# A change to a kernel

A Trainium2 kernel in raw Bass. Each change is traced through the code before it is run; then its result is given, and at the end why.

## The inputs

From the reference program:

~~~python
D_MODEL = 1024
BATCH = 1
SEQ = 1024
DEPTH = 1
DEC_BATCH = 1
DEC_SEQ = 64
PAST_LEN = 512
CHUNK = 64
HEAD_DIM = 64
A_HEADS = 8
A_KV = 2
IDX_HEADS = 4
IDX_DIM = 64
TOPK_MAX = 256
Q_BLOCK = 128
B_HEADS = 8
B_KV = 2
WINDOW = 128
W_CHUNKS = WINDOW // CHUNK
A_WIDTH = A_HEADS * HEAD_DIM
B_WIDTH = B_HEADS * HEAD_DIM
N_BUCKETS = 32
MAX_DISTANCE = 1024
EPS = 1e-6
NEG = -1e30
COL_NAMES = ('a_q', 'a_k', 'a_v', 'a_z', 'i_q', 'i_k', 'i_w', 'b_q', 'b_k', 'b_v', 'b_z', 'g_a', 'g_b')
COL_SIZES = (A_WIDTH, A_KV * HEAD_DIM, A_KV * HEAD_DIM, A_WIDTH, IDX_HEADS * IDX_DIM, IDX_DIM, IDX_HEADS,
             B_WIDTH, B_KV * HEAD_DIM, B_KV * HEAD_DIM, B_WIDTH, D_MODEL, D_MODEL)
IN_WIDTH = sum(COL_SIZES)
kernel_name = 'hybrid_dsa_swa_stream_step'
_drawn_inputs = setup_inputs
def setup_inputs(seed: int = 0) -> dict:
    key = jax.random.key(seed)
    ks = jax.random.split(key, 22)
    f32 = jnp.float32
    def nrm(k, shape, s=1.0):
        return s * jax.random.normal(k, shape, f32)
    wc = min(WINDOW, PAST_LEN)
    return {
        'x_prompt': nrm(ks[0], (BATCH, SEQ, D_MODEL)),
        'x_sample': nrm(ks[1], (DEC_BATCH, DEC_SEQ, D_MODEL)),
        'cache_a_k': nrm(ks[2], (DEPTH, DEC_BATCH, PAST_LEN, A_KV, HEAD_DIM)),
        'cache_a_v': nrm(ks[3], (DEPTH, DEC_BATCH, PAST_LEN, A_KV, HEAD_DIM)),
        'cache_a_ik': nrm(ks[4], (DEPTH, DEC_BATCH, PAST_LEN, IDX_DIM)),
        'cache_b_k': nrm(ks[5], (DEPTH, DEC_BATCH, wc, B_KV, HEAD_DIM)),
        'cache_b_v': nrm(ks[6], (DEPTH, DEC_BATCH, wc, B_KV, HEAD_DIM)),
        'c_prompt': nrm(ks[7], (BATCH, D_MODEL)),
        'c_sample': nrm(ks[8], (DEC_BATCH, D_MODEL)),
        'norm_g': 1.0 + nrm(ks[9], (DEPTH, D_MODEL), 0.05),
        'w_ada': nrm(ks[10], (DEPTH, D_MODEL, 3 * D_MODEL), 0.5 * D_MODEL ** -0.5),
        'b_ada': nrm(ks[11], (DEPTH, 3 * D_MODEL), 0.01),
        'w_in': nrm(ks[12], (DEPTH, D_MODEL, IN_WIDTH), D_MODEL ** -0.5),
        'a_q_norm': 1.0 + nrm(ks[13], (DEPTH, HEAD_DIM), 0.05),
        'a_k_norm': 1.0 + nrm(ks[14], (DEPTH, HEAD_DIM), 0.05),
        'b_q_norm': 1.0 + nrm(ks[15], (DEPTH, HEAD_DIM), 0.05),
        'b_k_norm': 1.0 + nrm(ks[16], (DEPTH, HEAD_DIM), 0.05),
        'b_sinks': nrm(ks[17], (DEPTH, B_HEADS)),
        'rel_bias': nrm(ks[18], (N_BUCKETS, A_HEADS + B_HEADS), 0.5),
        'w_oa': nrm(ks[19], (DEPTH, A_WIDTH, D_MODEL), A_WIDTH ** -0.5),
        'w_ob': nrm(ks[20], (DEPTH, B_WIDTH, D_MODEL), B_WIDTH ** -0.5),
        'w_out': nrm(ks[21], (DEPTH, D_MODEL, D_MODEL), D_MODEL ** -0.5),
    }
def setup_inputs(seed=0):
    import zlib
    import numpy as np
    out = dict(_drawn_inputs(seed))
    spreads = {}
    factors = {'cache_a_k': 5.068,
     'cache_a_v': 3.998,
     'cache_a_ik': 4.492,
     'b_ada': 4.099,
     'a_q_norm': 8.0,
     'b_q_norm': 43.38,
     'b_sinks': 64.0,
     'rel_bias': 6.302}
    for name, (base, spread) in spreads.items():
        noise = np.random.default_rng([zlib.crc32(name.encode()), seed]).standard_normal(out[name].shape)
        drawn = base * np.exp(spread * noise) if base else spread * noise
        out[name] = jnp.asarray(drawn.astype(out[name].dtype))
    for name, factor in factors.items():
        out[name] = (out[name] * factor).astype(out[name].dtype)
    return out
~~~

## The kernel

This version passes the check below. Parts that the changes do not touch are left out, as marked.

~~~python
import concourse.bass as bass
from concourse import mybir
from contextlib import ExitStack
F32 = mybir.dt.float32
F32R = mybir.dt.float32r
BF16 = mybir.dt.bfloat16
I32 = mybir.dt.int32
ALU = mybir.AluOpType
ACT = mybir.ActivationFunctionType
AX = mybir.AxisListType
D = 1024
KD = D // 128
SEQ, DEC, PAST, WIN = 1024, 64, 512, 128
TOK = SEQ + DEC
NT = SEQ // 128 + 1
SAMPLE = NT - 1
HD = 64
CHUNK = 64
IDX_W = 4 * HD + HD + 4
NAT_W = 1536
CW = 512
GROUPS = [(0, 384), (384, 384), (768, 320)]
NEG_BIG = 1e30
TAKEN = -3.0e38
KSEL, KSEL_S = 256, (PAST + DEC) // 4
BIAS_L = 1151
EPS = 1e-6
SBUF0 = 16512
def rows_of(t):
    return DEC if t == SAMPLE else 128
def keys_of(t):
    return PAST + DEC if t == SAMPLE else 128 * (t + 1)
def keys_b(t):
    return WIN + DEC if t == SAMPLE else (128 if t == 0 else 256)
def build_program(nc, t):
    ctx = ExitStack()
    with ctx:
        def at(name, shape, dt, offset):
            return nc.alloc_sbuf_tensor_at(name, shape, dt, offset=SBUF0 + offset)
        def sem(name):
            return ctx.enter_context(nc.semaphore(name))
        PS = ctx.enter_context(nc.psum_tensor("PS", [128, 8, 512], F32))
        def bank(b):
            return PS[:, b, :]
        HH = at("HH", [128, KD, TOK], F32R, 0)
        HL = at("HL", [128, KD, TOK], F32R, 34816)
        WB = 69632
        WH = [at(f"WH{i}", [128, KD, CW], F32R, WB + 32768 * i) for i in range(2)]
        WL = [at(f"WL{i}", [128, KD, CW], F32R, WB + 32768 * i + 16384) for i in range(2)]
        RAW = at("RAW", [128, 4, CW], F32, WB + 65536)
        XB = WB + 65536 + 8192
        XT = at("XT", [128, KD, TOK], F32, XB)
        IQT = at("IQT", [128, 4, TOK], F32R, XB)
        IKT = at("IKT", [128, 2, SEQ], F32R, XB + 17408)
        IKTS = at("IKTS", [128, 2, PAST + DEC], F32R, XB + 25600)
        STG2 = at("STG2", [128, 2, CW], F32, XB + 30208)
        STG = at("STG", [128, 3, CW], F32, XB)
        ZS = at("ZS", [128, 2, 384], F32, XB + 6144)
        ZC = at("ZC", [128, 2, 384], F32, XB + 9216)
        MASK = at("MASK", [128, 5184], BF16, XB + 24448)
        SCB = XB + 34816
        SC = at("SC", [128, 4800], F32, SCB)
        SM = SCB + 19200
        XNAT = [at(f"XN{i}", [128, D], F32, WB + 4096 * i) for i in range(8)] + \
               [at("XN8", [128, D], F32, 61440)]
        WADA = [at(f"WADA{k}", [128, 3 * D], F32, 12288 * k) for k in range(5)] + \
               [at(f"WADA{k}", [128, 3 * D], F32, WB + 32768 + 12288 * (k - 5)) for k in (5, 6)] + \
               [at("WADA7", [128, 3 * D], F32, SCB)]
        ONEH = at("ONEH", [32, BIAS_L], F32, WB + 32768 + 24576)
        BV = at("BV", [16, BIAS_L], F32, SCB + 12288)
        SQJ = at("SQJ", [128, D], F32, 65536)
        MROW = at("MROW", [2, 2 * D], F32, 61440)
        MROWG = at("MROWG", [2, D], F32, WB + 32768 + 24576)
        off = [SM]
        def small(name, shape, dt=F32):
            n = 1
            for s in shape[1:]:
                n *= s
            n *= 2 if dt == BF16 else 4
            h = at(name, shape, dt, off[0])
            off[0] += (n + 31) // 32 * 32
            return h
        IDF = small("IDF", [128, 128])
        IDR = small("IDR", [128, 128], F32R)
        IDB = small("IDB", [128, 128], BF16)
        GAM = small("GAM", [128, 4, HD])
        SINK = small("SINK", [128, 8])
        NSINK = small("NSINK", [128, 8])
        CS = small("CS", [128, KD, 2])
        CG = small("CG", [128, KD, 2])
        CSIL = small("CSIL", [128, KD, 2])
        NG = small("NG", [128, KD])
        BADA = small("BADA", [128, 24])
        RELB = small("RELB", [32, 16])
        MOD = small("MOD", [128, 24, 2])
        SCL = small("SCL", [128, KD, 2])
        SS = small("SS", [128, NT])
        RV = small("RV", [128, NT])
        RI = small("RI", [128, NT], I32)
        RT = small("RT", [128, NT])
        RY = small("RY", [128, NT])
        IW = small("IW", [128, NT, 4])
        GROW = small("GROW", [16, 128])
        M8 = small("M8", [128, 2, 8])
        NM = small("NM", [128, 2, 8])
        DEN = small("DEN", [128, 2, 8])
        ES = small("ES", [128, 2, 8])
        SD = small("SD", [128, 8])
        RDEN = small("RDEN", [128, 8])
        IN2 = [at(f"IN{i}", [128, 6, 2, HD], F32R, off[0] + 3072 * i) for i in range(2)]
        NIDX = at("NIDX", [128, 2, IDX_W], F32, off[0] + 6144)
        CIK = at("CIK", [128, 4, HD], F32, off[0] + 6144 + 2624)
        SSQ = at("SSQ", [128, NT * 20], F32, off[0] + 9792)
        RVQ = at("RVQ", [128, NT * 20], F32, off[0])
        RIQ = at("RIQ", [128, NT * 20], I32, off[0] + 768)
        RTQ = at("RTQ", [128, NT * 20], F32, off[0] + 1536)
        RYQ = at("RYQ", [128, NT * 20], F32, XB + 23552)
        assert SBUF0 + off[0] + 9792 + 720 <= 229344, off[0]
        BTA = at("BTA", [128, 8, 1024], F32, 0)
        BTB = at("BTB", [128, 8, 256], F32, 32768)
        KTA = at("KTA", [128, 2, 2, SEQ], F32R, 40960)
        KTAS = at("KTAS", [128, 2, 2, PAST + DEC], F32R, 57344)
        QKV = at("QKV", [128, 2, NAT_W], F32, WB)
        QS = at("QS", [128, 16, 2, HD], F32R, WB + 12288)
        KS = at("KS", [128, 4, 4, HD], F32R, WB + 20480)
        QT = [at("QT0", [128, 16, 128], F32R, WB + 24576), at("QT1", [128, 16, 128], F32R, WB + 65536)]
        BT0 = at("BT0", [128, 8, 128], F32, WB + 65536)
        VA0 = at("VA0", [128, 128], F32, SCB + 18432)
        KTB = at("KTB", [128, 2, 2, SEQ], F32R, 102400)
        KTBS = at("KTBS", [128, 2, 2, WIN + DEC], F32R, 118784)
        VA = at("VA", [128, 8, 128], F32, 121856)
        VAS = at("VAS", [128, 5, 128], F32, 125952)
        VB = at("VB", [128, 8, 128], F32, 128512)
        VBS = at("VBS", [128, 2, 128], F32, 132608)
        XNB = at("XNB", [128, 20, HD], F32, XB + 6144)
        XG = at("XG", [128, 20, HD], F32, XB + 12288)
        LG = [at("LG0", [128, 1024], F32, XB), at("LG1", [128, 1024], F32, XB + 17408)]
        ATTN = [at("ATTN0", [128, 512], F32, XB + 4096), at("ATTN1", [128, 512], F32, 67584)]
        PB = [at("PB0", [128, 1024], F32, SCB), at("PB1", [128, 1024], F32, SCB + 4096), at("PB2", [128, 1024], F32, off[0] + 4096)]
        ZT = at("ZT", [128, 4, 128], F32, XB + 21504)
        PT = at("PT", [128, 2, 1024], F32, SCB + 8192)
        KSC = at("KSC", [128, 2, 4, HD], F32R, SCB + 16384)
        ATS = at("ATS", [128, 2, 4, 128], F32, off[0])
        CK = at("CK", [128, 5, 128], F32, off[0] + 8192)
        ZH = at("ZH", [128, KD, TOK], F32R, 0)
        ZL = at("ZL", [128, KD, TOK], F32R, 34816)
        MH = at("MH", [128, KD, TOK], F32R, 69632)
        ML = at("ML", [128, KD, TOK], F32R, 104448)
        ZST = [at(f"ZST{g}", [128, KD, GROUPS[g][1]], F32, (WB, WB + 12288, 122880)[g]) for g in range(3)]
        WOH = [at("WOH0", [128, KD, 128], F32R, 135168), at("WOH1", [128, KD, 128], F32R, XB)]
        WOL = [at("WOL0", [128, KD, 128], F32R, 139264), at("WOL1", [128, KD, 128], F32R, XB + 4096)]
        ORAW = at("ORAW", [128, 2, KD, 128], F32, XB + 8192)
        GT = at("GT", [128, 3, 2, 384], F32, XB + 16384)
        TM = at("TM", [128, 2, 3, 384], F32, XB + 25600)
        GATE = at("GATE", [128, 2, D], F32, SCB)
        YW = 256
        NYC = D // YW
        UH = [at("UH0", [128, KD, YW], F32R, SCB + 8192)] + \
             [at(f"UH{i}", [128, KD, YW], F32R, 16384 * (i - 1)) for i in range(1, NYC)]
        UL = [at("UL0", [128, KD, YW], F32R, off[0])] + \
             [at(f"UL{i}", [128, KD, YW], F32R, 16384 * (i - 1) + 8192) for i in range(1, NYC)]
        UQ = [at("UQ0", [128, 2, YW], F32, SCB + 16384), at("UQ1", [128, 2, YW], F32, off[0] + 8192)]
        URAW = [at(f"URAW{i}", [128, KD, YW], F32, XB + 8192 * i) for i in range(2)]
        XR = at("XR", [128, 3, YW], F32, 57344)
        YT = at("YT", [128, 3, YW], F32, 57344 + 3072)
        YO = at("YO", [128, 3, YW], F32, 57344 + 6144)
        snat = nc.dram_tensor("snat", [TOK, NAT_W], F32).ap()
        gz = nc.dram_tensor("gz", [3 * D, TOK], F32).ap()
        attd = nc.dram_tensor("attd", [D, TOK], F32).ap()
        btad = nc.dram_tensor("btad", [128, 8, 1024], F32).ap()
        btbd = nc.dram_tensor("btbd", [128, 8, 256], F32).ap()
        bvd = nc.dram_tensor("bvd", [16, BIAS_L], F32).ap()
        gated = nc.dram_tensor("gated", [2 * KD, 128], F32).ap()
# ... lines 174 to 196 left out
        gated_out = sem("gated_out")
# ... lines 198 to 249 left out
        uq_in = [sem(f"uq_in{i}") for i in range(2)]
# ... lines 251 to 254 left out
        ow_lo = sem("ow_lo")
# ... lines 256 to 259 left out
        m_lo = sem("m_lo")
        gate_in = sem("gate_in")
        uraw_in = [sem(f"uraw_in{i}") for i in range(2)]
        u_hi = sem("u_hi")
        u_lo = sem("u_lo")
# ... lines 265 to 268 left out
        y_out = [sem(f"y_out{i}") for i in range(3)]
        SOFF = {}
        o = 0
        for tt in range(2, NT):
            SOFF[tt] = o
            o += keys_of(tt)
        MOFF = {}
        o = 0
        for tt in range(NT):
            MOFF[tt] = o
            o += keys_of(tt)
        PARTS = [(0, 256), (256, 640), (640, TOK)]
        def tcols(tt):
            return slice(128 * tt, 128 * tt + rows_of(tt))
        CHUNKS = [("idx", 0, IDX_W)]
# ... lines 284 to 286 left out
        NCH = len(CHUNKS)
        PIECES = []
# ... lines 289 to 293 left out
        NP = len(PIECES)
        PEND = [len([1 for c, _, _ in PIECES if c <= e]) for e in range(NCH)]
        ZP = [p for p, (c, j, w) in enumerate(PIECES) if w[0] == "z"]
        NAT0 = 4
        STG_Q = [p - NT for p in range(NP)]
        NST = [len([q for q in STG_Q if q >= 0 and q % 3 == i]) for i in range(3)]
        W_FIRST = 4
        def ibank(i):
            return (0, 1, 4, 5)[i] if i < NAT0 else 0
        def pbank(p):
            return (1, 1, 1, 1, 1, 0, 1, 0, 1)[p] if p < NT else (p - 7) % 4
        ITEMS = NT + PAST // 128
        EARLY_ROUNDS = 8
        SCORED = [tt for tt in range(2, NT)]
        SHEADS = [(tt, h) for tt in SCORED for h in range(4)]
        UNITS = [(tt, br, h) for tt in range(NT) for br in range(2) for h in range(8)]
        NU = len(UNITS)
        OPROJ = [(0, 0), (0, 1), (1, 0), (1, 1), (0, 2), (1, 2)] + [(j, g) for j in range(2, KD) for g in range(3)]
        def unit_keys(u):
            tt, br, _ = UNITS[u]
            return keys_b(tt) if br else keys_of(tt)
        S0, S1 = -23, NU + 9
        TP = {s: [] for s in range(S0, S1)}
# ... lines 317 to 320 left out
        for tt in range(NT):
# ... lines 322 to 330 left out
        TQ = [(s, x) for s in range(S0, S1) for x in TP[s]]
        TIDX = {x: q for q, (_, x) in enumerate(TQ)}
        EARLY_T = 4
        assert all(TQ[n][1] == ("Q", 0, n) for n in range(EARLY_T))
        PREP0 = {16 * (tt - 1): tt for tt in range(NT)}
        CACHE_STEP = {16 * (2 + i): i for i in range(5)}
        LOAD_AT, NORM_AT, SPLIT_AT = -7, -5, 2
        def prep(s, after):
            return PREP0.get(s - after)
        def k_stores(tt):
            return tt + 1 + (tt >= SAMPLE - 1) + (tt >= SAMPLE)
        EV = []
# ... lines 343 to 349 left out
        def evacs(q):
            return EV[:q + 1].count("V"), EV[:q + 1].count("S")
        def wait_evacs(eng, q):
            v, a = evacs(q)
            if v:
                eng.wait_ge(tev_dve, v)
            if a:
                eng.wait_ge(tev_act, a)
        def wait_evac(eng, q):
            eng.wait_ge(tev_dve if EV[q] == "V" else tev_act, evacs(q)[EV[q] == "S"])
        def last_t(u):
            return TIDX[("P", u, (unit_keys(u) + 511) // 512 - 1)]
# ... lines 362 to 399 left out
        def rsqrt_chain(link, out, ss, v, i, tmp, scale):
            link(nc.vector.tensor_scalar(v, ss, scale, EPS, ALU.mult, ALU.add))
            link(nc.vector.tensor_scalar(i, v.bitcast(I32), 1, None, ALU.arith_shift_right))
            link(nc.vector.tensor_scalar(i, i, -1.0, float(0x5F3759DF), ALU.mult, ALU.add))
            for step in range(3):
                y = out if step else i.bitcast(F32)
                link(nc.vector.tensor_tensor(tmp, y, y, ALU.mult))
                link(nc.vector.tensor_tensor(tmp, tmp, v, ALU.mult))
                link(nc.vector.tensor_scalar(tmp, tmp, -0.5, 1.5, ALU.mult, ALU.add))
                link(nc.vector.tensor_tensor(out, y, tmp, ALU.mult))
        w_all_v = t["w_all"].rearrange("(k p) n -> p k n", p=128)
        N_SMALL = 7
        block = ctx.enter_context(nc.Block())
        @block.sync
        def _(sp):
            def raw_load(n):
                c, k = n // KD, n % KD
                if c >= NCH:
                    return
                if n >= 4:
                    sp.wait_ge(lo_done, n - 3)
                _, c0, cw = CHUNKS[c]
                sp.dma_start(RAW[:, n % 4, 0:cw], w_all_v[:, k, c0:c0 + cw]).then_inc(raw_in[n % 4], 16)
            def wada_load(k):
                sp.dma_start(WADA[k][:], t["w_ada"][128 * k:128 * (k + 1), :]).then_inc(wada_in[k], 16)
            def xn_load(tt):
                src = t["x_sample"] if tt == SAMPLE else t["x_prompt"][tcols(tt), :]
                sp.dma_start(XNAT[tt][0:rows_of(tt), :], src).then_inc(x_in[tt], 16)
# ... lines 428 to 521 left out
            def o_load(j):
                if j >= KD:
                    return
                if j >= 2:
                    sp.wait_ge(ow_lo, j - 1)
                sp.dma_start(ORAW[:, j % 2, :, :], wo_v[:, :, 128 * j:128 * (j + 1)]).then_inc(oraw_in[j % 2], 16)
            def z_load(g):
                for i in range(2):
                    sp.wait_ge(att_out[i], 16 * min(3 * (g + 1), NT))
                g0, gn = GROUPS[g]
                sp.dma_start(ZST[g][:], att_v[:, :, g0:g0 + gn]).then_inc(z_in[g], 16)
            def g_load(i):
                j, g = OPROJ[i]
                g0, gn = GROUPS[g]
                for b in range(2):
                    sp.dma_start(GT[:, i % 3, b, 0:gn], gz[D * (1 + b) + 128 * j:D * (1 + b) + 128 * (j + 1), g0:g0 + gn]).then_inc(g_in[i % 3], 16)
            def early_loads():
                sp.wait_ge(qs_lo, NT)
                sp.wait_ge(tr_pe, TIDX[("K", SAMPLE, 1)] + 1)
                sp.wait_ge(k_out, 16 * k_stores(SAMPLE))
                sp.wait_ge(xn4_ready, NT)
                z_load(0)
                z_load(1)
                for j in range(2):
                    o_load(j)
            for s in range(S0, S1):
# ... lines 548 to 555 left out
                if tt is not None and tt >= 2:
                    sp.wait_ge(xg_ready, tt - 1)
                    sp.dma_start(QKV[0:rows_of(tt), tt % 2, :], snat[tcols(tt), :]).then_inc(qkv_in[tt % 2], 16)
                if s % 8 == 0 and 8 <= s < NU + 8:
                    g = s // 8 - 1
                    if g >= 1:
                        wait_evac(sp, TIDX[("A", (g - 1) // 2, (g - 1) % 2)])
                    sp.dma_start(ZT[:, :, 0:rows_of(g // 2)],
                                 gz[512 * (g % 2):512 * (g % 2) + 512, tcols(g // 2)].rearrange("(b p) n -> p b n", p=128)).then_inc(zt_in, 16)
                tt = prep(s, SPLIT_AT)
                if tt is not None:
# ... lines 567 to 583 left out
            for i in range(3 * KD):
# ... lines 585 to 589 left out
                if i == 6:
                    sp.wait_ge(gated_out, 16)
                    for b in range(2):
                        sp.dma_start(GATE[:, b, :], bass.AP(gated.tensor, 128 * b, [[0, 128], [256, KD], [1, 128]])).then_inc(gate_in, 16)
                if g == 2:
                    o_load(j + 2)
                if g == 1 and 2 <= j < 6:
                    q = j - 2
                    if q >= 2:
                        sp.wait_ge(u_lo, 2 * (q - 1))
                    sp.dma_start(UQ[q % 2][:], wout_v[:, 2 * q:2 * q + 2, 0:YW]).then_inc(uq_in[q % 2], 16)
            sp.wait_ge(o_pe, 3 * KD)
            def u_load(c):
                if c >= 3:
                    sp.wait_ge(u_lo, KD * (c - 1))
                sp.dma_start(URAW[c % 2][:], wout_v[:, :, YW * c:YW * (c + 1)]).then_inc(uraw_in[c % 2], 16)
            def x_load(i):
                if i >= NYC * NT:
                    return
                c, tt = i // NT, i % NT
                if i >= 3:
                    sp.wait_ge(y_add, i - 2)
                src = t["x_sample"] if tt == SAMPLE else t["x_prompt"][tcols(tt), :]
                sp.dma_start(XR[0:rows_of(tt), i % 3, :], src[:, YW * c:YW * (c + 1)]).then_inc(xr_in[i % 3], 16)
            for i in range(3):
                x_load(i)
            u_load(1)
            u_load(2)
            for i in range(NYC * NT):
                c, tt = i // NT, i % NT
                if i == NT + 4:
                    u_load(3)
                x_load(i + 3)
                sp.wait_ge(y_add, i + 1)
                dst = t["y_sample"] if tt == SAMPLE else t["y_prompt"][tcols(tt), :]
                sp.dma_start(dst[:, YW * c:YW * (c + 1)], YO[0:rows_of(tt), i % 3, :]).then_inc(y_out[i % 3], 16)
            for i in range(3):
                sp.wait_ge(y_out[i], 16 * NYC * NT // 3)
# ... lines 628 to 631 left out
        def u_low(pool, c):
            for k in range(KD):
                pool.wait_ge(u_hi, KD * c + k + 1)
                nc.gpsimd.tensor_tensor(UL[c][:, k, :], URAW[c % 2][:, k, :], UH[c][:, k, :].bitcast(F32), ALU.subtract).then_inc(u_lo, 1)
        @block.gpsimd
        def _(pool):
            def w_lo(n):
                c, k = n // KD, n % KD
                if c >= NCH:
                    return
                cw = CHUNKS[c][2]
                pool.wait_ge(hi_done, n + 1)
                nc.gpsimd.tensor_tensor(WL[c % 2][:, k, 0:cw], RAW[:, n % 4, 0:cw],
                                        WH[c % 2][:, k, 0:cw].bitcast(F32), ALU.subtract).then_inc(lo_done, 1)
            for n in range(KD):
                w_lo(n)
            pool.wait_ge(mod_pe, 1)
            for n in range(KD, KD + W_FIRST):
                w_lo(n)
            for i in range(ITEMS):
                slot = IN2[i % 2]
                r = rows_of(i) if i < NT else 128
                pool.wait_ge(idx_hi, i + 1)
                if i < NT:
                    nc.gpsimd.tensor_tensor(slot[0:r, 0:4, 1, :], NIDX[0:r, i % 2, 0:256].rearrange("p (h d) -> p h d", h=4),
# ... lines 657 to 668 left out
            for p, (c, j, w) in enumerate(PIECES):
                if c == 1:
                    continue
                if w[0] == "z":
                    z = ZP.index(p)
                    q = STG_Q[p]
                    gn = GROUPS[w[2]][1]
                    pool.wait_ge(piece_ev, p + 1)
                    pool.wait_ge(stg_out[q % 3], 16 * (q // 3))
                    nc.gpsimd.tensor_tensor(STG[:, q % 3, 0:gn], ZS[:, z % 2, 0:gn], ZC[:, z % 2, 0:gn], ALU.mult).then_inc(z_pool, 1)
                if j < KD:
                    w_lo(KD * (c + 1) + j)
            pool.wait_ge(z_pool, len(ZP))
            pool.wait_ge(rms_ready, 1)
            for s in range(S0, S1):
                tt = prep(s, NORM_AT)
                if tt is not None:
                    r = rows_of(tt)
                    q = QKV[0:r, tt % 2, :]
                    pool.wait_ge(qkv_in[tt % 2], 16 * (tt // 2 + 1))
                    for g, (c0, h0, n) in enumerate(((0, 0, 8), (512, 8, 2), (768, 10, 8), (1280, 18, 2))):
                        last = nc.gpsimd.tensor_tensor(
                            XG[0:r, h0:h0 + n, :], q[:, c0:c0 + 64 * n].rearrange("p (h d) -> p h d", h=n),
                            GAM[0:r, g:g + 1, :].broadcast_to([r, n, HD]), ALU.mult)
                    last.then_inc(xg_ready, 1)
                    pool.wait_ge(xg_ready, tt + 1)
                    if tt >= 1:
                        pool.wait_ge(k_out, 16 * k_stores(tt - 1))
                        pool.wait_ge(qs_lo, tt)
                    nc.gpsimd.tensor_tensor(XNB[0:r, :, :], XG[0:r, :, :],
                                            RYQ[0:r, 20 * tt:20 * tt + 20].unsqueeze(2).broadcast_to([r, 20, HD]), ALU.mult).then_inc(xn4_ready, 1)
                tt = prep(s, SPLIT_AT)
                if tt is not None:
                    r = rows_of(tt)
                    pool.wait_ge(qs_hi, tt + 1)
                    for br in range(2):
                        nc.gpsimd.tensor_tensor(QS[0:r, 8 * br:8 * br + 8, 1, :], XNB[0:r, 10 * br:10 * br + 8, :],
# ... lines 706 to 711 left out
                if s in CACHE_STEP:
                    i = CACHE_STEP[s]
                    pool.wait_ge(cache_hi, i + 1)
                    for b in range(2):
                        last = nc.gpsimd.tensor_tensor(KSC[:, :, 2 + b, :], CK[:, i, :].rearrange("p (h d) -> p h d", h=2),
                                                       KSC[:, :, 0, :].bitcast(F32), ALU.subtract)
                    last.then_inc(cache_lo, 1)
            for j in range(2):
                pool.wait_ge(ow_hi, j + 1)
                nc.gpsimd.tensor_tensor(WOL[j % 2][:], ORAW[:, j % 2, :, :], WOH[j % 2][:].bitcast(F32), ALU.subtract).then_inc(ow_lo, 1)
            for i in range(3 * KD):
                j, g = OPROJ[i]
                g0, gn = GROUPS[g]
                pool.wait_ge(m_hi, i + 1)
                nc.gpsimd.tensor_tensor(ML[:, j, g0:g0 + gn], TM[:, i % 2, 2, 0:gn], MH[:, j, g0:g0 + gn].bitcast(F32), ALU.subtract).then_inc(m_lo, 1)
                if g == 2 and j + 2 < KD:
                    pool.wait_ge(ow_hi, j + 3)
                    nc.gpsimd.tensor_tensor(WOL[j % 2][:], ORAW[:, j % 2, :, :], WOH[j % 2][:].bitcast(F32), ALU.subtract).then_inc(ow_lo, 1)
                if g == 1 and 2 <= j < 6:
                    q = j - 2
                    pool.wait_ge(u_hi, 2 * (q + 1))
                    nc.gpsimd.tensor_tensor(UL[0][:, 2 * q:2 * q + 2, :], UQ[q % 2][:], UH[0][:, 2 * q:2 * q + 2, :].bitcast(F32), ALU.subtract).then_inc(u_lo, 2)
            u_low(pool, 1)
            for i in range(NYC * NT):
                c, tt = i // NT, i % NT
                if tt == 4 and c + 2 < NYC:
                    u_low(pool, c + 2)
                r = rows_of(tt)
                pool.wait_ge(y_mul, i + 1)
                pool.wait_ge(xr_in[i % 3], 16 * (i // 3 + 1))
                if i >= 3:
                    pool.wait_ge(y_out[i % 3], 16 * (i // 3))
                nc.gpsimd.tensor_tensor(YO[0:r, i % 3, :], YT[0:r, i % 3, :], XR[0:r, i % 3, :], ALU.add).then_inc(y_add, 1)
        @block.scalar
        def _(act):
            def w_hi(n):
                c, k = n // KD, n % KD
                if c >= NCH:
                    return
                cw = CHUNKS[c][2]
                act.wait_ge(raw_in[n % 4], 16 * (n // 4 + 1))
                if k == 0 and c == 2:
                    act.wait_ge(idx_pe, NT)
                if k == 0 and c >= 3:
                    act.wait_ge(piece_pe, PEND[c - 2])
                nc.scalar.activation(WH[c % 2][:, k, 0:cw], RAW[:, n % 4, 0:cw], ACT.Copy).then_inc(hi_done, 1)
            act.wait_ge(c_in, 16)
            nc.scalar.activation(CG[:], CS[:], ACT.Sigmoid).then_inc(c_sig, 1)
            for q in range(2 * NT):
# ... lines 761 to 763 left out
                nc.scalar.activation(XT[:, 4 * half:4 * half + 4, tcols(tt)],
                                     bank(q % 2).rearrange("p (k n) -> p k n", k=4)[:, :, 0:r], ACT.Copy).then_inc(xt_evac, 1)
            for n in range(KD):
                w_hi(n)
            act.wait_ge(ada_done, 1)
            nc.scalar.copy(MROW[:, D:2 * D], PS[0:2, 4:6, :].rearrange("p b n -> p (b n)")).then_inc(mrow_act, 1)
            def idx_out(i):
                r = rows_of(i)
                act.wait_ge(idx_pe, i + 1)
                if i >= 2:
                    act.wait_ge(ik_out[i % 2], 16 * (i // 2))
                    act.wait_ge(idx_lo, i - 1)
                nc.scalar.activation(NIDX[0:r, i % 2, :], bank(ibank(i))[0:r, 0:IDX_W], ACT.Copy).then_inc(idx_evac, 1)
            for part, (a, b) in enumerate(PARTS):
                if part == 2:
                    idx_out(0)
                for k in range(KD):
                    act.wait_ge(h_ready, KD * part + k + 1)
                    nc.scalar.activation(HH[:, k, a:b], XT[:, k, a:b], ACT.Copy).then_inc(hh_done, 1)
                    if part == 1:
                        w_hi(KD + k)
            def relus(tt):
                for h in range(4):
                    n = SHEADS.index((tt, h))
                    r, nk = rows_of(tt), keys_of(tt)
                    act.wait_ge(score_pe, n + 1)
                    v = PS[0:r, 4 + 2 * (n % 2):6 + 2 * (n % 2), :].rearrange("p b n -> p (b n)")[:, 0:nk]
                    nc.scalar.activation(v, v, ACT.Relu, scale=HD ** -0.5 * 0.5).then_inc(relu_done, 1)
            def nat_evac(c, j, p):
                r = rows_of(j)
                dst = STG2[0:r, p % 2, :] if c == 1 else STG[0:r, STG_Q[p] % 3, :]
                if c == 1 and p >= 2:
                    act.wait_ge(stg2_out[p % 2], 16 * (p // 2))
                nc.scalar.activation(dst, bank(pbank(p))[0:r, :], ACT.Copy).then_inc(nat_copied, 1)
                act.wait_ge(nat_copied, p + 1)
                blocks = [b for b in range(8) if (8 * (c - 1) + b) % 12 < 10]
# ... lines 800 to 837 left out
            def high_parts(tt):
                r = rows_of(tt)
                act.wait_ge(xn4_ready, tt + 1)
                if tt >= 1:
                    act.wait_ge(tr_pe, TIDX[("K", tt - 1, 1)] + 1)
                    act.wait_ge(qs_lo, tt)
                for b in range(2):
                    nc.scalar.activation(QS[0:r, 8 * b:8 * b + 8, 0, :], XNB[0:r, 10 * b:10 * b + 8, :], ACT.Copy)
                    for d in range(2):
                        last = nc.scalar.activation(KS[0:r, 2 * b:2 * b + 2, d, :], XNB[0:r, 10 * b + 8:10 * b + 10, :], ACT.Copy)
                last.then_inc(qs_hi, 1)
            def bias_table(j):
                if j < 4:
                    cols, dst, first = slice(256 * j, 256 * j + 256), btad, 127 + 256 * j
                else:
                    cols, dst, first = slice(0, 256), btbd, 8 * BIAS_L + 895
                act.wait_ge(bvd_out, 16)
                nc.scalar.dma_start(dst[:, :, cols].rearrange("p h j -> h p j"),
                                    bass.AP(bvd.tensor, first, [[BIAS_L, 8], [-1, 128], [1, 256]])).then_inc(bias_out, 16)
# ... lines 857 to 883 left out
            def attention_high(g, half):
                g0, gn = GROUPS[g]
                act.wait_ge(z_in[g], 16)
                ks = slice(4 * half, 4 * half + 4)
                nc.scalar.activation(ZH[:, ks, g0:g0 + gn], ZST[g][:, ks, :], ACT.Copy).then_inc(az_hi, 1)
            for s in range(S0, S1):
                if s == 0:
# ... lines 891 to 906 left out
                if s == NU - 3:
                    act.wait_ge(oraw_in[0], 16)
                    act.wait_ge(qk_pe, NU - 16)
                    nc.scalar.activation(WOH[0][:], ORAW[:, 0, :, :], ACT.Copy).then_inc(ow_hi, 1)
                if s in (NU - 1, NU + 1):
                    act.wait_ge(min_done, NU - 8)
# ... lines 913 to 931 left out
            act.wait_ge(oraw_in[1], 16)
            nc.scalar.activation(WOH[1][:], ORAW[:, 1, :, :], ACT.Copy).then_inc(ow_hi, 1)
            for i in range(3 * KD):
                j, g = OPROJ[i]
                g0, gn = GROUPS[g]
                act.wait_ge(m_dve, i + 1)
                nc.scalar.activation(MH[:, j, g0:g0 + gn], TM[:, i % 2, 2, 0:gn], ACT.Copy).then_inc(m_hi, 1)
                if i == 1:
                    for half in range(2):
                        attention_high(2, half)
                if g == 2 and j + 2 < KD:
                    act.wait_ge(oraw_in[j % 2], 16 * (j // 2 + 2))
                    act.wait_ge(o_pe, i + 1)
                    nc.scalar.activation(WOH[j % 2][:], ORAW[:, j % 2, :, :], ACT.Copy).then_inc(ow_hi, 1)
                if g == 1 and 2 <= j < 6:
                    q = j - 2
                    act.wait_ge(uq_in[q % 2], 16 * (q // 2 + 1))
                    nc.scalar.activation(UH[0][:, 2 * q:2 * q + 2, :], UQ[q % 2][:], ACT.Copy).then_inc(u_hi, 2)
            for c in range(1, NYC):
                act.wait_ge(uraw_in[c % 2], 16 * ((c + 1) // 2))
                for k in range(KD):
                    nc.scalar.activation(UH[c][:, k, :], URAW[c % 2][:, k, :], ACT.Copy).then_inc(u_hi, 1)
        @block.vector
        def _(dve):
            V = nc.vector
            steps = [0]
            def link(ins):
                steps[0] += 1
                ins.then_inc(dve_step, 1)
                dve.wait_ge(dve_step, steps[0])
# ... lines 962 to 995 left out
            def h_low(part, k):
                a, b = PARTS[part]
                dve.wait_ge(hh_done, KD * part + k + 1)
                V.tensor_tensor(HL[:, k, a:b], XT[:, k, a:b], HH[:, k, a:b].bitcast(F32), ALU.subtract).then_inc(hl_done, 1)
            def idx_high(i):
                r = rows_of(i)
                slot = IN2[i % 2]
                if i >= 2:
                    dve.wait_ge(idx_t, i - 1)
                dve.wait_ge(idx_evac, i + 1)
                V.tensor_copy(slot[0:r, 0:4, 0, :], NIDX[0:r, i % 2, 0:256].rearrange("p (h d) -> p h d", h=4))
                V.tensor_copy(IW[0:r, i, :], NIDX[0:r, i % 2, 320:324])
                V.tensor_copy(slot[0:r, 4, :, :], NIDX[0:r, i % 2, 256:320].unsqueeze(1).broadcast_to([r, 2, HD])).then_inc(idx_hi, 1)
# ... lines 1009 to 1057 left out
            def mask(tt):
                r, nk = rows_of(tt), keys_of(tt)
                V.tensor_scalar(MASK[0:r, MOFF[tt]:MOFF[tt] + nk], SC[0:r, SOFF[tt]:SOFF[tt] + nk],
                                -2.0e38, NEG_BIG, ALU.is_gt, ALU.mult).then_inc(mask_done, 1)
# ... lines 1062 to 1084 left out
            def attention_low(q):
                g, ks = q // 2, slice(4 * (q % 2), 4 * (q % 2) + 4)
                g0, gn = GROUPS[g]
                dve.wait_ge(az_hi, q + 1)
                V.tensor_tensor(ZL[:, ks, g0:g0 + gn], ZST[g][:, ks, :], ZH[:, ks, g0:g0 + gn].bitcast(F32), ALU.subtract).then_inc(az_lo, 1)
# ... lines 1090 to 1151 left out
            for i in range(3 * KD):
# ... lines 1153 to 1156 left out
                if i >= 2:
                    dve.wait_ge(m_lo, i - 1)
                V.tensor_tensor(TM[:, i % 2, 0, 0:gn], bank(2 * (i % 2))[:, 0:gn], GT[:, i % 3, 0, 0:gn], ALU.mult)
                link(V.tensor_tensor(TM[:, i % 2, 1, 0:gn], bank(2 * (i % 2) + 1)[:, 0:gn], GT[:, i % 3, 1, 0:gn], ALU.mult))
                V.tensor_tensor(TM[:, i % 2, 2, 0:gn], TM[:, i % 2, 0, 0:gn], TM[:, i % 2, 1, 0:gn], ALU.add).then_inc(m_dve, 1)
                if i == 1:
                    for q in range(4, 6):
                        attention_low(q)
            dve.wait_ge(gate_in, 32)
            for i in range(NYC * NT):
                c, tt = i // NT, i % NT
# ... lines 1168 to 1171 left out
                V.tensor_tensor(YT[0:r, i % 3, :], bank(4 + i % 3)[0:r, 0:YW],
                                GATE[0:r, int(tt == SAMPLE), YW * c:YW * (c + 1)], ALU.mult).then_inc(y_mul, 1)
        @block.tensor
        def _(pe):
            T = nc.tensor
            def three(out, wh, wl, mh, ml, first, last):
                T.matmul(out, wh, mh, start=first, stop=False)
                T.matmul(out, wh, ml, start=False, stop=False)
                return T.matmul(out, wl, mh, start=False, stop=last)
            def ada(k):
                pe.wait_ge(wada_in[k], 16)
                for c in range(6):
                    last = T.matmul(bank(2 + c)[0:2, :], CSIL[:, k, :], WADA[k][:, 512 * c:512 * (c + 1)],
                                    start=(k == 0), stop=(k == KD - 1))
                return last
            def bias_rows(i):
                n = min(512, BIAS_L - 512 * i)
                if i == 2:
                    pe.wait_ge(bias_sb, 1)
                T.matmul(bank(i % 2)[0:16, 0:n], RELB[:], ONEH[:, 512 * i:512 * i + n], start=True, stop=True).then_inc(bias_pe, 1)
            def x_transposes(tt):
                r = rows_of(tt)
                pe.wait_ge(xn_ready, tt + 1)
                for half in range(2):
                    q = 2 * tt + half
                    if q >= 2:
                        pe.wait_ge(xt_evac, q - 1)
                    for b in range(4):
                        k = 4 * half + b
                        last = T.transpose(bank(q % 2)[:, 128 * b:128 * b + r], XNAT[tt][0:r, 128 * k:128 * (k + 1)], IDF[0:r, 0:r])
                    last.then_inc(xt_pe, 1)
# ... lines 1203 to 1232 left out
            def score_head(tt, h):
                r, nk = rows_of(tt), keys_of(tt)
                keys = IKTS if tt == SAMPLE else IKT
                n = SHEADS.index((tt, h))
                if n >= 2:
                    pe.wait_ge(acc_done, n - 1)
                for b in range(0, nk, 512):
                    m = min(512, nk - b)
                    out = PS[0:r, 4 + 2 * (n % 2) + b // 512, 0:m]
                    for part in range(2):
                        last = T.matmul(out, IQT[:, h, tcols(tt)], keys[:, part, b:b + m], start=(part == 0), stop=(part == 1))
                last.then_inc(score_pe, 1)
            def piece(p, quarters=range(4)):
# ... lines 1246 to 1257 left out
                H, L = WH[c % 2], WL[c % 2]
# ... lines 1259 to 1269 left out
            def score(tt, p):
                for h in range(4):
                    if h == 0:
                        if p is not None:
                            piece(p, [0])
                        pe.wait_ge(idx_tev, ITEMS if tt == SAMPLE else tt + 1)
                    score_head(tt, h)
                    if p is not None and h >= 1:
                        piece(p, [h])
            def project(i):
                r = rows_of(i)
                part = [q for q in range(3) if PARTS[q][1] >= 128 * i + r][0]
                pe.wait_ge(hl_done, KD * (part + 1))
                if i >= NAT0:
                    pe.wait_ge(idx_evac, 1 if i == NAT0 else i)
                for k in range(KD):
                    last = three(bank(ibank(i))[0:r, 0:IDX_W], HH[:, k, tcols(i)], HL[:, k, tcols(i)],
                                 WH[0][:, k, 0:IDX_W], WL[0][:, k, 0:IDX_W], k == 0, k == KD - 1)
                last.then_inc(idx_pe, 1)
# ... lines 1289 to 1412 left out
            for i in range(3 * KD):
                j, g = OPROJ[i]
                g0, gn = GROUPS[g]
                if g == 0:
                    pe.wait_ge(ow_lo, j + 1)
                if j == 0:
                    pe.wait_ge(az_lo, 2 * (g + 1))
# ... lines 1420 to 1426 left out
            for i in range(NYC * NT):
                c, tt = i // NT, i % NT
                if c == 0 and tt % 3 == 0:
                    pe.wait_ge(m_lo, 3 * (KD - 1) + tt // 3 + 1)
                if tt == 0:
                    pe.wait_ge(u_lo, KD * (c + 1))
                if i >= 3:
                    pe.wait_ge(y_mul, i - 2)
                for k in range(KD):
                    last = three(bank(4 + i % 3)[0:rows_of(tt), 0:YW], MH[:, k, tcols(tt)], ML[:, k, tcols(tt)],
                                 UH[c][:, k, :], UL[c][:, k, :], k == 0, k == KD - 1)
                last.then_inc(y_pe, 1)
    return nc
_OUTS = [((1, SEQ, D)), ((1, DEC, D)),
         (1, 1, SEQ, 2, HD), (1, 1, SEQ, 2, HD), (1, 1, SEQ, HD), (1, 1, WIN, 2, HD), (1, 1, WIN, 2, HD),
         (1, 1, DEC, 2, HD), (1, 1, DEC, 2, HD), (1, 1, DEC, HD), (1, 1, WIN, 2, HD), (1, 1, WIN, 2, HD)]
_OUT_NAMES = ["y_prompt", "y_sample", "pa_k", "pa_v", "pa_ik", "pb_k", "pb_v", "sa_k", "sa_v", "sa_ik", "sb_k", "sb_v"]
_OUT_SHAPES = [(SEQ, D), (DEC, D), (SEQ, 128), (SEQ, 128), (SEQ, HD), (WIN, 128), (WIN, 128),
               (DEC, 128), (DEC, 128), (DEC, HD), (WIN, 128), (WIN, 128)]
def kernel(**inputs):
# ... lines 1447 to 1453 left out
    def cols(v):
        return np.ascontiguousarray(v.reshape(-1, 128).T)
# ... lines 1456 to 1476 left out
    for name, a in arrays.items():
        a = np.ascontiguousarray(a)
        ins[f"in_{name}"] = a
        t[name] = nc.dram_tensor(f"in_{name}", a.shape, mybir.dt.from_np(a.dtype), kind="ExternalInput").ap()
    for name, shape in zip(_OUT_NAMES, _OUT_SHAPES):
        t[name] = nc.dram_tensor(f"out_{name}", shape, F32, kind="ExternalOutput").ap()
# ... lines 1483 to 1486 left out
~~~

## The check

Each version is built for the chip and then run in the instruction-level simulator with its race detector on. The run must end, and the outputs must be finite and agree with the reference within bounds. A version can fail by a data race, a semaphore race, a deadlock, NaN or inf, wrong values, a read of memory that it has not written, or a refusal by the build. The simulator fills memory that was never written with NaN and refuses most reads of bytes that still belong to an earlier tile.

## Change 1, to the kernel above

~~~diff
--- before.py
+++ after.py
@@ -152,18 +152,18 @@
         ORAW = at("ORAW", [128, 2, KD, 128], F32, XB + 8192)
         GT = at("GT", [128, 3, 2, 384], F32, XB + 16384)
         TM = at("TM", [128, 2, 3, 384], F32, XB + 25600)
-        GATE = at("GATE", [128, 2, D], F32, SCB)
-        YW = 256
+        YW = 512
         NYC = D // YW
-        UH = [at("UH0", [128, KD, YW], F32R, SCB + 8192)] + \
-             [at(f"UH{i}", [128, KD, YW], F32R, 16384 * (i - 1)) for i in range(1, NYC)]
-        UL = [at("UL0", [128, KD, YW], F32R, off[0])] + \
-             [at(f"UL{i}", [128, KD, YW], F32R, 16384 * (i - 1) + 8192) for i in range(1, NYC)]
-        UQ = [at("UQ0", [128, 2, YW], F32, SCB + 16384), at("UQ1", [128, 2, YW], F32, off[0] + 8192)]
-        URAW = [at(f"URAW{i}", [128, KD, YW], F32, XB + 8192 * i) for i in range(2)]
-        XR = at("XR", [128, 3, YW], F32, 57344)
-        YT = at("YT", [128, 3, YW], F32, 57344 + 3072)
-        YO = at("YO", [128, 3, YW], F32, 57344 + 6144)
+        GATE = at("GATE", [128, 2, D], F32, 0)
+        UH = [at("UH0", [128, KD, YW], F32R, SCB), at("UH1", [128, KD, YW], F32R, 8192)]
+        UL0 = [at("UL0", [128, 4, YW], F32R, off[0]), at("UL4", [128, 4, YW], F32R, XB + 8192)]
+        UL1 = at("UL1", [128, KD, YW], F32R, 24576)
+        UL = [[UL0[k // 4][:, k % 4, :] for k in range(KD)], [UL1[:, k, :] for k in range(KD)]]
+        UQ = [at("UQ0", [128, YW], F32, SCB + 16384), at("UQ1", [128, YW], F32, off[0] + 8192)]
+        URAW = at("URAW", [128, KD, YW], F32, XB + 16384)
+        XR = at("XR", [128, 3, YW], F32, 40960)
+        YT = at("YT", [128, 3, YW], F32, 40960 + 6144)
+        YO = at("YO", [128, 3, YW], F32, 40960 + 12288)
         snat = nc.dram_tensor("snat", [TOK, NAT_W], F32).ap()
         gz = nc.dram_tensor("gz", [3 * D, TOK], F32).ap()
         attd = nc.dram_tensor("attd", [D, TOK], F32).ap()
@@ -309,6 +309,8 @@
         UNITS = [(tt, br, h) for tt in range(NT) for br in range(2) for h in range(8)]
         NU = len(UNITS)
         OPROJ = [(0, 0), (0, 1), (1, 0), (1, 1), (0, 2), (1, 2)] + [(j, g) for j in range(2, KD) for g in range(3)]
+        UQ_AT = {i: q for q, i in enumerate((8, 10, 12, 14, 18, 19, 20, 21))}
+        YS = NYC * NT
         def unit_keys(u):
             tt, br, _ = UNITS[u]
             return keys_b(tt) if br else keys_of(tt)
@@ -587,52 +589,42 @@
                     sp.wait_ge(m_dve, i - 2)
                 if i >= 1:
                     g_load(i)
-                if i == 6:
-                    sp.wait_ge(gated_out, 16)
-                    for b in range(2):
-                        sp.dma_start(GATE[:, b, :], bass.AP(gated.tensor, 128 * b, [[0, 128], [256, KD], [1, 128]])).then_inc(gate_in, 16)
                 if g == 2:
                     o_load(j + 2)
-                if g == 1 and 2 <= j < 6:
-                    q = j - 2
+                if i in UQ_AT:
+                    q = UQ_AT[i]
                     if q >= 2:
-                        sp.wait_ge(u_lo, 2 * (q - 1))
-                    sp.dma_start(UQ[q % 2][:], wout_v[:, 2 * q:2 * q + 2, 0:YW]).then_inc(uq_in[q % 2], 16)
+                        sp.wait_ge(u_lo, q - 1)
+                    sp.dma_start(UQ[q % 2][:], wout_v[:, q, 0:YW]).then_inc(uq_in[q % 2], 16)
             sp.wait_ge(o_pe, 3 * KD)
-            def u_load(c):
-                if c >= 3:
-                    sp.wait_ge(u_lo, KD * (c - 1))
-                sp.dma_start(URAW[c % 2][:], wout_v[:, :, YW * c:YW * (c + 1)]).then_inc(uraw_in[c % 2], 16)
             def x_load(i):
-                if i >= NYC * NT:
+                if i >= YS:
                     return
                 c, tt = i // NT, i % NT
                 if i >= 3:
                     sp.wait_ge(y_add, i - 2)
                 src = t["x_sample"] if tt == SAMPLE else t["x_prompt"][tcols(tt), :]
                 sp.dma_start(XR[0:rows_of(tt), i % 3, :], src[:, YW * c:YW * (c + 1)]).then_inc(xr_in[i % 3], 16)
+            sp.wait_ge(gated_out, 16)
+            for b in range(2):
+                sp.dma_start(GATE[:, b, :], bass.AP(gated.tensor, 128 * b, [[0, 128], [256, KD], [1, 128]])).then_inc(gate_in, 16)
             for i in range(3):
                 x_load(i)
-            u_load(1)
-            u_load(2)
-            for i in range(NYC * NT):
+            sp.wait_ge(m_lo, 3 * KD)
+            for k in range(0, KD, 4):
+                sp.dma_start(URAW[:, k:k + 4, :], wout_v[:, k:k + 4, YW:2 * YW]).then_inc(uraw_in[k // 4], 16)
+            for i in range(YS):
                 c, tt = i // NT, i % NT
-                if i == NT + 4:
-                    u_load(3)
                 x_load(i + 3)
                 sp.wait_ge(y_add, i + 1)
                 dst = t["y_sample"] if tt == SAMPLE else t["y_prompt"][tcols(tt), :]
                 sp.dma_start(dst[:, YW * c:YW * (c + 1)], YO[0:rows_of(tt), i % 3, :]).then_inc(y_out[i % 3], 16)
             for i in range(3):
-                sp.wait_ge(y_out[i], 16 * NYC * NT // 3)
+                sp.wait_ge(y_out[i], 16 * YS // 3)
             sp.wait_ge(ik_out[0], 16 * 5)
             sp.wait_ge(ik_out[1], 16 * 4)
             sp.wait_ge(copy_out, 16 * 6)
             sp.wait_ge(k_out, 16 * k_stores(SAMPLE))
-        def u_low(pool, c):
-            for k in range(KD):
-                pool.wait_ge(u_hi, KD * c + k + 1)
-                nc.gpsimd.tensor_tensor(UL[c][:, k, :], URAW[c % 2][:, k, :], UH[c][:, k, :].bitcast(F32), ALU.subtract).then_inc(u_lo, 1)
         @block.gpsimd
         def _(pool):
             def w_lo(n):
@@ -727,21 +719,24 @@
                 if g == 2 and j + 2 < KD:
                     pool.wait_ge(ow_hi, j + 3)
                     nc.gpsimd.tensor_tensor(WOL[j % 2][:], ORAW[:, j % 2, :, :], WOH[j % 2][:].bitcast(F32), ALU.subtract).then_inc(ow_lo, 1)
-                if g == 1 and 2 <= j < 6:
-                    q = j - 2
-                    pool.wait_ge(u_hi, 2 * (q + 1))
-                    nc.gpsimd.tensor_tensor(UL[0][:, 2 * q:2 * q + 2, :], UQ[q % 2][:], UH[0][:, 2 * q:2 * q + 2, :].bitcast(F32), ALU.subtract).then_inc(u_lo, 2)
-            u_low(pool, 1)
-            for i in range(NYC * NT):
+                if i in UQ_AT:
+                    q = UQ_AT[i]
+                    pool.wait_ge(u_hi, q + 1)
+                    if q == 4:
+                        pool.wait_ge(ow_lo, KD)
+                    nc.gpsimd.tensor_tensor(UL[0][q], UQ[q % 2][:], UH[0][:, q, :].bitcast(F32), ALU.subtract).then_inc(u_lo, 1)
+            for i in range(YS):
                 c, tt = i // NT, i % NT
-                if tt == 4 and c + 2 < NYC:
-                    u_low(pool, c + 2)
                 r = rows_of(tt)
                 pool.wait_ge(y_mul, i + 1)
                 pool.wait_ge(xr_in[i % 3], 16 * (i // 3 + 1))
                 if i >= 3:
                     pool.wait_ge(y_out[i % 3], 16 * (i // 3))
                 nc.gpsimd.tensor_tensor(YO[0:r, i % 3, :], YT[0:r, i % 3, :], XR[0:r, i % 3, :], ALU.add).then_inc(y_add, 1)
+                if i < KD // 2:
+                    for k in range(2 * i, 2 * i + 2):
+                        pool.wait_ge(u_hi, KD + k + 1)
+                        nc.gpsimd.tensor_tensor(UL[1][k], URAW[:, k, :], UH[1][:, k, :].bitcast(F32), ALU.subtract).then_inc(u_lo, 1)
         @block.scalar
         def _(act):
             def w_hi(n):
@@ -943,14 +938,13 @@
                     act.wait_ge(oraw_in[j % 2], 16 * (j // 2 + 2))
                     act.wait_ge(o_pe, i + 1)
                     nc.scalar.activation(WOH[j % 2][:], ORAW[:, j % 2, :, :], ACT.Copy).then_inc(ow_hi, 1)
-                if g == 1 and 2 <= j < 6:
-                    q = j - 2
+                if i in UQ_AT:
+                    q = UQ_AT[i]
                     act.wait_ge(uq_in[q % 2], 16 * (q // 2 + 1))
-                    nc.scalar.activation(UH[0][:, 2 * q:2 * q + 2, :], UQ[q % 2][:], ACT.Copy).then_inc(u_hi, 2)
-            for c in range(1, NYC):
-                act.wait_ge(uraw_in[c % 2], 16 * ((c + 1) // 2))
-                for k in range(KD):
-                    nc.scalar.activation(UH[c][:, k, :], URAW[c % 2][:, k, :], ACT.Copy).then_inc(u_hi, 1)
+                    nc.scalar.activation(UH[0][:, q, :], UQ[q % 2][:], ACT.Copy).then_inc(u_hi, 1)
+            for k in range(KD):
+                act.wait_ge(uraw_in[k // 4], 16)
+                nc.scalar.activation(UH[1][:, k, :], URAW[:, k, :], ACT.Copy).then_inc(u_hi, 1)
         @block.vector
         def _(dve):
             V = nc.vector
@@ -1169,7 +1163,7 @@
                 dve.wait_ge(y_pe, i + 1)
                 if i >= 3:
                     dve.wait_ge(y_add, i - 2)
-                V.tensor_tensor(YT[0:r, i % 3, :], bank(4 + i % 3)[0:r, 0:YW],
+                V.tensor_tensor(YT[0:r, i % 3, :], bank(4 + i % 3)[0:r, :],
                                 GATE[0:r, int(tt == SAMPLE), YW * c:YW * (c + 1)], ALU.mult).then_inc(y_mul, 1)
         @block.tensor
         def _(pe):
@@ -1433,8 +1427,8 @@
                 if i >= 3:
                     pe.wait_ge(y_mul, i - 2)
                 for k in range(KD):
-                    last = three(bank(4 + i % 3)[0:rows_of(tt), 0:YW], MH[:, k, tcols(tt)], ML[:, k, tcols(tt)],
-                                 UH[c][:, k, :], UL[c][:, k, :], k == 0, k == KD - 1)
+                    last = three(bank(4 + i % 3)[0:rows_of(tt), :], MH[:, k, tcols(tt)], ML[:, k, tcols(tt)],
+                                 UH[c][:, k, :], UL[c][k], k == 0, k == KD - 1)
                 last.then_inc(y_pe, 1)
     return nc
 _OUTS = [((1, SEQ, D)), ((1, DEC, D)),
~~~

### Trace

1. The diff in order.
 - Layout: `YW` 256→512, so `NYC` = 2. `GATE` moves to 0. `UH0` is at SCB, `UH1` at 8192. `UL` is split into `UL0`, `UL4` and `UL1`. `UQ` is one k-row per slot, `URAW` a single buffer at XB+16384, and `XR`/`YT`/`YO` sit at 40960.
 - Constants: `UQ_AT` and `YS` = 18.
 - SP: the GATE load moves behind `o_pe`; UQ loads follow `UQ_AT`; URAW loads in two halves after `m_lo`.
 - GpSimd: `u_low` is removed; UL[0] is made one k at a time; UL[1] is made inside the y loop.
 - ScalarE: `u_hi` now rises by 1 per k; UH1 is made from URAW.
 - VectorE and PE: full banks 4..6, and `UL[c][k]`.

2. Addresses, relative to SBUF0: WB = 69632, XB = 143360, SCB = 178176, SM = 197376. The `small` tensors add up to 4320 bytes, so off[0] = 201696. The limit is 229344 − 16512 = 212832.
 - GATE 0..8192; UH1 8192..24576; UL1 24576..40960.
 - XR 40960..47104; YT ..53248; YO ..59392.
 - UL4 151552..159744; URAW 159744..176128.
 - UH0 178176..194560; UQ0 194560..196608, below SM.
 - UL0 201696..209888; UQ1 209888..211936, which is 896 bytes under the limit.
 The final-phase buffers do not overlap one another, and MH/ML (69632..139264) are clear of them.

3. Can GATE, XR, YT, YO, UH1 or UL1 overwrite ZH or ZL (0..69632) while they are read? SP has `sp.wait_ge(o_pe, 3 * KD)` before the GATE load and `x_load`. PE's 24th increment follows all output-projection reads; the Trainium skill says that matmuls complete in program order. UH1 waits for `uraw_in`, which SP starts after that wait. UL1 waits for `u_hi` ≥ 9..16, later still. YT needs `gate_in` 32, YO needs `y_mul`. VectorE's reads of ZH in `attention_low` precede `az_lo`, on which PE waited. Ordered.

4. Does URAW overwrite live GT (XB+16384..25600) or TM (XB+25600..34816)? SP waits `m_lo` ≥ 24 first. GpSimd's last ML waits `m_hi` 24, ACT's last MH waits `m_dve` 24, and VectorE's third op of i=23 comes after the linked second op. The first, unlinked op reads GT too; VectorE is a strict FIFO, and the second op, issued behind it on the same pipe, is waited on by `link`. A FIFO alone does not prove completion, but the wait in `link` on the second op covers the first op, issued before it on VectorE, and the add carrying `m_dve` is issued after that wait. GT slots are already reloaded under `m_dve` (with the i−2 wait), the same dependence. URAW starts only after two further engine hops. No fault shown here.

5. UL4 lies on ORAW (XB+8192..16384). Who still reads ORAW? Pool makes WOL for j=0,1 at the start, then at i = 4, 5, 8, 11, 14, 17 for j = 2..7: eight `ow_lo`. UL4's first write is q=4, i=18, behind `if q == 4: pool.wait_ge(ow_lo, KD)`. Each WOL waited on `ow_hi` up to 8, so ACT's ORAW reads have finished as well, and no o_load remains (`j >= KD` returns). Closed by that added wait.

6. UH0 now covers PB0/PB1/PT at SCB, formerly GATE's and UH0's place. First write: ACT at i=8, after `m_dve` 9. i=4 is (0,2), whose PE work waits `az_lo` 6, which needs z_in[2], which needs all att_out stores. All attention is therefore over. SP's UQ0 load over KSC at i=8 follows `sp.wait_ge(m_dve, i - 2)` = 6, which covers i=4 too. UQ1 over CK comes at i=10. UL0 over ATS and PB2 follows `u_hi` 1. The condition on the SP wait is partly left out; z_load(2)'s own att_out waits on SP are not all visible either, but with the wait at i≥8 the chain holds.

7. UQ rotation and counts. q=0..7 at i = 8, 10, 12, 14, 18, 19, 20, 21. `uq_in[q % 2]` waits 16, 16, 32, 32, 48, 48, 64, 64: one 16-count DMA per visit, right. Reload of q=2 waits `u_lo` 1: pool's q=0 has read UQ0 after `u_hi` 1, so ACT has read it as well. q=7 waits `u_lo` 6, which frees q=5's slot. Each next load in a slot follows its predecessor's full count, so no wait is met by mixed DMAs.

8. Can SP's new waits cycle?
 - i=12 needs u_lo 1, from pool i=8: m_hi 9, m_dve 9, GT for i=8, all issued earlier.
 - i=18 needs u_lo 3 from pool i=12.
 - i=19 needs u_lo 4 from i=14.
 - i=20 needs u_lo 5 from i=18, whose GT and UQ were loaded at SP i=18.
 - i=21 needs u_lo 6 from i=19, loaded at SP i=19.
 ACT at i=8 needs oraw_in[0] at 48: o_load(4) is issued at SP i=8 before the UQ load, and its `ow_lo` 3 comes from pool i=4. ACT's `o_pe` 9 needs no later load. No cycle.

9. The y phase. SP: gate, x_load 0..2, `m_lo` 24, URAW halves, loop. PE i=0 needs u_lo 8 (pool i=21) and m_lo 22. Pool i=0 adds, then makes UL[1][0..1] after u_hi 9 and 10, which depends only on URAW; i=3 ends with k=7, u_lo 16. PE i=9 (c=1, tt=0) waits `u_lo` 16, and pool has no dependence on i=9 before that. Last trip i=17: y_add 18, and y_out[i] = 96 = 16·18//3 with six stores per slot. XR reload waits y_add i−2, YO reuse waits y_out, and YT reuse waits y_add, all with slot stride 3. Progress is complete.

10. `uraw_in` is still two semaphores, each incremented once to 16; ACT waits `uraw_in[k // 4]`, 16. Only ACT raises `u_hi` (8, then 16) and only pool raises `u_lo`, in queue order. `gate_in` 32 is the full count of both DMAs. `gated_out` was already awaited at i=6, so it is reached by then. No ambiguous wait.

11. Operands. The matmul output is 512 fp32, exactly one bank, and the moving operand is 512 columns, the limit the Trainium skill gives. `UL[c][k]` is a [128, 512] F32R slice in both lists, and GpSimd touches SBUF only. Banks 4..6 rotate: PE waits y_mul i−2 before reuse; o-projection uses 0..3. `GATE[..., 512c:512c+512]` matches YT and the bank slice. wout columns 0:512 feed UH0/UL0, 512:1024 feed UH1/UL1, each k written before its count is awaited; products and order over k are unchanged.

12. Weighing: no fault was found. The riskiest new access is the URAW load over GT and TM, closed by `sp.wait_ge(m_lo, 3 * KD)`; next is UL4 over ORAW, closed by `pool.wait_ge(ow_lo, KD)`. Left-out lines leave slight doubt about an unseen use of a moved buffer. The forecast is a pass.

Verdict before the run: it passes the check (chance of passing: 90 in 100).

### Result

The version passed the check. It also gave the right result on a Trainium2 chip.

## Why change 1 passed

A near version failed with a semaphore race:

~~~text
SemaphoreRace: Activation (I-3483) waits for semaphore $218 uraw_in >= 16, which can be met by SP (I-844) (incremented it to 16) and also by SP (I-845) (incremented it to 32): on hardware the wait may pass after either.
~~~

From that version to this one:

~~~diff
--- before.py
+++ after.py
@@ -260,5 +260,5 @@
         m_lo = sem("m_lo")
         gate_in = sem("gate_in")
-        uraw_in = sem("uraw_in")
+        uraw_in = [sem(f"uraw_in{i}") for i in range(2)]
         u_hi = sem("u_hi")
         u_lo = sem("u_lo")
@@ -613,5 +613,5 @@
             sp.wait_ge(m_lo, 3 * KD)
             for k in range(0, KD, 4):
-                sp.dma_start(URAW[:, k:k + 4, :], wout_v[:, k:k + 4, YW:2 * YW]).then_inc(uraw_in, 16)
+                sp.dma_start(URAW[:, k:k + 4, :], wout_v[:, k:k + 4, YW:2 * YW]).then_inc(uraw_in[k // 4], 16)
             for i in range(YS):
                 c, tt = i // NT, i % NT
@@ -944,5 +944,5 @@
                     nc.scalar.activation(UH[0][:, q, :], UQ[q % 2][:], ACT.Copy).then_inc(u_hi, 1)
             for k in range(KD):
-                act.wait_ge(uraw_in, 16 * (k // 4 + 1))
+                act.wait_ge(uraw_in[k // 4], 16)
                 nc.scalar.activation(UH[1][:, k, :], URAW[:, k, :], ACT.Copy).then_inc(u_hi, 1)
         @block.vector
~~~

The easiest place to break is the load of the second weight half. SP issues two DMAs back to back into `URAW`, and ScalarE starts on the first four k rows while the second may still be in flight. What keeps it right is `.then_inc(uraw_in[k // 4], 16)` with `act.wait_ge(uraw_in[k // 4], 16)`: each semaphore receives one DMA only, so 16 has one meaning.

The near version put both DMAs on one `uraw_in` and waited `16 * (k // 4 + 1)`. Its message names the pair: I-3483 waits for 16, which I-844 can meet, "incremented it to 16", and also I-845, "incremented it to 32". The rule is in the message, and the Trainium skill's DMA page gives the hardware ground: a DMA's 16 counts come from engines that finish independently, so with two DMAs on one semaphore the count can reach 16 before the first has landed, and ScalarE could copy stale rows into `UH[1]`.

The `UQ` loads repeat on their semaphores safely: a slot is reloaded only after `sp.wait_ge(u_lo, q - 1)`, which follows ScalarE's wait on that slot's previous load.

The buffers moved to 0..59392, `URAW` and `UL4` hold through `sp.wait_ge(o_pe, 3 * KD)`, `sp.wait_ge(m_lo, 3 * KD)` and `pool.wait_ge(ow_lo, KD)`; `UH0`, `UL0` and `UQ` rest on the `m_dve` chain of step 6.

The trace in hindsight. The forecast was right. Step 10 met the deciding place: two semaphores, each raised once to 16. Step 12 ranked `URAW` over `GT` and `TM` as riskiest; the near run shows the semaphore split was another real risk.

Step 5's counts hold: the condition `g == 2 and j + 2 < KD` with `OPROJ` gives i = 4, 5, 8, 11, 14, 17 with j = 0..5, making j + 2 = 2..7. One clause of step 10 does not fit the new version: "`gated_out` was already awaited at i=6" is true only of the version before, since the diff removes that wait and puts `sp.wait_ge(gated_out, 16)` after the `o_pe` wait, just before the `GATE` loads. The conclusion stands, because the new wait itself orders those loads. 

Step 6 leaned on the partly left-out SP wait and the left-out attention stores, and step 12 allowed for an unseen use of a moved buffer in the left-out lines. The pass settles these doubts for the simulator; the stated chip result was right too.

To carry over. When one load is split into several DMAs that may be in flight together and a consumer waits for each part, check that each part has its own semaphore, or that the next DMA is issued only after the earlier count has been awaited.
